# A change to a kernel

A Trainium2 kernel in raw Bass. Each change is traced through the code before it is run; then its result is given, and at the end why.

## The inputs

From the reference program:

~~~python
D_MODEL = 1024
BATCH = 1
SEQ = 256
DEPTH = 2
D_MIX = D_MODEL
N_DIRS = 2
DN_HEADS = 4
DN_DK = 128
DN_DV = 128
DN_KEY = DN_HEADS * DN_DK
DN_VAL = DN_HEADS * DN_DV
DN_CONV = 5
DN_CHUNK = 64
HY_WIDTH = D_MIX - DN_VAL
HY_ORDER = 2
HY_SHORT = 3
HY_EMB = 33
HY_FILTER_HIDDEN = 64
HY_DIRS = 2
HY_FAST_DECAY_PCT = 0.3
HY_SLOW_DECAY_PCT = 1.5
HY_DECAY_TARGET = 1e-2
D_FF = 2816
RMS_EPS = 1e-6
_O_Q = DN_KEY
_O_K = 2 * DN_KEY
_O_V = _O_K + DN_VAL
_O_Z = _O_V + DN_VAL
_O_B = _O_Z + N_DIRS * DN_HEADS
_O_A = _O_B + N_DIRS * DN_HEADS
D_IN = _O_A + 3 * HY_WIDTH
IN_SPLITS = (_O_Q, _O_K, _O_V, _O_Z, _O_B, _O_A)
DA_HEADS = 4
DA_QK_DIM = 64
DA_V_DIM = 2 * DA_QK_DIM
RET_HEADS = 4
RET_QK_DIM = 64
RET_V_DIM = 64
RET_CHUNK = 128
SC_WIDTH = 256
SC_GROUPS = 4
CONV_W = 3
REL_BUCKETS = 32
REL_MAX_DIST = 128
ROPE_THETA = 10000.0
Q_BLOCK = 128
EPS = 1e-6
N_BRANCH = 3
DA_QK_W = DA_HEADS * 2 * DA_QK_DIM
DA_V_W = DA_HEADS * DA_V_DIM
RET_QK_W = RET_HEADS * RET_QK_DIM
def setup_inputs(seed=0):
    out = dict(first_inputs(seed))
    for name, value in second_inputs(seed + 1).items():
        if name != "x":
            out[name + "_2"] = value
    return out
def setup_inputs(seed=0):
    import zlib
    import numpy as np
    out = dict(_drawn_inputs(seed))
    spreads = {}
    factors = {'dn_norm': 3.93,
     'hy_f_freq': 8.0,
     'hy_norm': 2.749,
     'ffn2_norm': 4.392,
     'b_gate_2': 8.0,
     'da_q_norm_g_2': 4.211,
     'da_k_norm_g_2': 4.69,
     'da_subln_g_2': 4.041,
     'ret_norm_g_2': 5.753,
     'sc_conv_b_2': 6.973,
     'ffn_conv_b_2': 7.08}
    for name, (base, spread) in spreads.items():
        noise = np.random.default_rng([zlib.crc32(name.encode()), seed]).standard_normal(out[name].shape)
        drawn = base * np.exp(spread * noise) if base else spread * noise
        out[name] = __import__('jax').numpy.asarray(drawn.astype(out[name].dtype))
    for name, factor in factors.items():
        out[name] = (out[name] * factor).astype(out[name].dtype)
    return out
~~~

## The kernel

This version passes the check below. Parts that the changes do not touch are left out, as marked.

~~~python
import math
from contextlib import ExitStack
import numpy as np
import concourse.bass as bass
import concourse.mybir as mybir
F32 = mybir.dt.float32
F32R = mybir.dt.float32r
I32 = mybir.dt.int32
F16 = mybir.dt.float16
ALU = mybir.AluOpType
ACT = mybir.ActivationFunctionType
AX_X = mybir.AxisListType.X
P = 128
D = 1024
L = 256
RB = L // P
KC = D // P
DEPTH = 2
FF = 2816
NF = FF // P
EPS = 1e-6
KB = 1024
HEADS, DIRS, DN = 4, 2, 512
HYW, EMB, HID = 512, 33, 64
CONV1, CONV_HY = 5, 3
D_IN = 4 * DN + 2 * DIRS * HEADS + 3 * HYW
COL_BA = 4 * DN
COL_HY = COL_BA + 2 * DIRS * HEADS
LEVELS = 7
DA_W, RET_W, SC_W = 512, 256, 256
IN2 = 3 * DA_W + 4 * RET_W + 3 * SC_W + 3 * D
BUCKETS, MAX_DIST = 32, 128
HK = 384
MASKED = -1e30
RAW, SLOTS = 3, 4
HALF = 1024
AHEAD = 3
def kinds1():
    ffn = ["A"] * (2 * NF) + ["B"] * NF
    return ffn + ["A"] * 28 + ["B"] * 8 + ffn
def kinds2():
    return ["A"] * 50 + ["B"] * 16 + ["A"] * (2 * NF) + ["B"] * NF
# ... lines 43 to 45 left out
def constants():
# ... lines 47 to 64 left out
            a = (i // s % 2 == 0) & (j // s == i // s + 1)
            lev.append(a if d == 0 else a.T)
    c["masks"] = np.concatenate([neg, np.stack(lev, 1)], 1).astype(np.float16)
    t, f = np.arange(L, dtype=f8)[:, None], np.arange(L, dtype=f8)[None, :]
    th = 2 * math.pi / (2 * L)
    nyq = np.where(f == 0, np.cos(math.pi * t), 0)
    def six(tt, sign, nq):
        co, si = np.cos(th * tt * f), -sign * np.sin(th * tt * f)
        si[:, 0] = 0
        con = co.copy()
        con[:, 0] = nq
        sin_n = si.copy()
        sin_n[:, 0] = nq
        return [co[:, :P], co[:, P:], si[:, :P], si[:, P:], con[:, :P], sin_n[:, :P]]
    fwd = np.stack(six(t, 1, np.cos(math.pi * t[:, 0])), 1)
    bwd = np.stack(six(t + 1, -1, np.cos(math.pi * (t[:, 0] + 1))), 1)
    bwd[L - 1] = 0
    inv_re = np.cos(th * f.T * t.T) * np.where(f.T == 0, 1, 2) / (2 * L)
    inv_im = -np.sin(th * f.T * t.T) * 2 / (2 * L)
    inv_im[0] = np.cos(math.pi * t[:, 0]) / (2 * L)
    inv = np.concatenate([inv_re, inv_im], 0)
    lay = lambda a: a.reshape(a.shape[0] // P, P, -1).transpose(1, 0, 2)
    c["dft"] = np.concatenate([lay(fwd).reshape(P, -1), lay(bwd[:, :5]).reshape(P, -1),
                               lay(inv).reshape(P, -1)], 1).astype(np.float32)
    tt = np.linspace(0.0, 1.0, L)[:, None]
    bands = (EMB - 1) // 2
    ang = (2 * math.pi / L) * t * np.linspace(1e-4, bands - 1, bands)[None]
    c["feats"] = np.concatenate([tt, np.cos(ang), -np.sin(ang)], 1).T.astype(np.float32).copy()
    deltas = np.abs(np.linspace(math.log(1e-2) / 1.5, math.log(1e-2) / 0.3, HYW))
    c["decay"] = lay(np.exp(-tt * deltas)).astype(np.float32)
    inv_f = 10000.0 ** (-np.arange(32, dtype=f8) / 32)
    an = inv_f[np.arange(P) % 32][:, None] * np.arange(L)[None]
    co, si = np.cos(an), np.sin(an)
    c["rotary"] = np.stack([co, si, co / 8, si / 8], 1).astype(np.float32)
    lg = np.log(1.0 - 2.0 ** (-5.0 - np.arange(4)))
    dm = np.zeros((P, 4, 3 * P))
    for h in range(4):
        dg = np.where(j >= i, np.exp(lg[h] * np.maximum(j - i, 0)), 0)
        dm[:, h] = np.concatenate([dg, np.exp(lg[h] * (P + j - i)), dg], 1)
    c["retdecay"] = dm.astype(np.float32)
    n = np.arange(L)
    half = BUCKETS // 2
    large = half + (np.log(np.maximum(n, 1) / half) / math.log(MAX_DIST / half) * (BUCKETS - half)).astype(int)
    bucket = np.where(n < half, n, np.minimum(large, BUCKETS - 1))
    oh = np.zeros((BUCKETS, HK))
# ... lines 110 to 115 left out
    def __init__(self, sem, per, start=0):
        self.sem, self.per, self.start = sem, per, start
    def due(self, l, k):
        return l * self.per + (self.start + k)
class Chain:
    def __init__(self, sem, start, per):
        self.sem, self.start, self.per, self.n = sem, start, per, 0
    def step(self, l):
        self.n += 1
        return l * self.per + (self.start + self.n)
def emit(nc, ins, out, count):
    steps = {}
    with ExitStack() as ctx:
        def sem(name):
            return ctx.enter_context(nc.semaphore(name))
        def sb(name, shape, dt=F32):
            return ctx.enter_context(nc.sbuf_tensor(name, shape, dt))
        def psum(name, shape):
            return ctx.enter_context(nc.psum_tensor(name, shape, F32))
# ... lines 135 to 145 left out
        cols = sb("cols", [P, P])
# ... lines 147 to 160 left out
        ARENA = 107 * KB
        slab = sb("slab", [P, ARENA // 4])
        at0 = nc.sbuf_base - ARENA
        def at(name, kb, shape, dt=F32):
            n = 4 * int(np.prod(shape[1:]))
            assert kb * KB + n <= ARENA, name
            return nc.alloc_sbuf_tensor_at(name, shape, dt, offset=at0 + int(kb * KB))
        hT_hi = at("hT_hi", 0, [P, NF, L], F32R)
        hT_lo = at("hT_lo", 22, [P, NF, L], F32R)
        sg = at("sg", 44, [P, 2, L])
        hfull = at("hfull", 46, [P, 2, L])
        xn = at("xn", 87, [P, RB, D])
        gconv = at("gconv", 48, [P, 2, L])
        spec = at("spec", 0, [P, 2, 5, HYW])
        filt = at("filt", 20, [P, RB, 4, HYW])
        qkvT = at("qkvT", 20, [P, 12, L])
        zT = at("zT", 32, [P, 4, L])
        hyT = at("hyT", 36, [P, 12, L])
        Ysp = at("Ysp", 36, [P, 4, HYW])
        ytmp = at("ytmp", 44, [P, 2, HYW])
        dft = at("dft", 48, [P, 3840])
        dft_f = dft[:, 0:1536].rearrange("p (r b f) -> p r b f", r=RB, b=6)
        dft_b = dft[:, 1536:2816].rearrange("p (r b f) -> p r b f", r=RB, b=5)
        dft_i = dft[:, 2816:3840].rearrange("p (b t) -> p b t", b=4)
        wfilt = at("wfilt", 63, [HID, 4 * HYW])
        decay = at("decay", 71, [P, RB, HYW])
        hynat = at("hynat", 63, [P, RB, 3, HYW])
        featsT = at("featsT", 99.0, [EMB, L])
        fw = at("fw", 100.0, [HID, 4, HID])
        hdn = at("hdn", 101.0, [HID, L])
        farg = at("farg", 102.0, [HID, 2, L])
        skip = at("skip", 83, [P, 2, HYW])
        zz = at("zz", 103, [P, RB, HYW])
        knat = at("knat", 75, [P, RB, HEADS, P])
        vnat = at("vnat", 79, [P, RB, HEADS, P])
        sq = at("sq", 87, [P, 8, L])
        rr = at("rr", 95, [P, 8, L])
        attnT = at("attnT", 83, [P, 4, 4, P])
        DT = at("DT", 91, [P, 4, 4, P])
        MT = at("MT", 0, [P, 4, 4, P])
        T = at("T", 8, [P, 4, 4, P])
        U = at("U", 36, [P, 4, 4, P])
        Pp = at("Pp", 63, [P, 4, 4, P])
        Mm = at("Mm", 99, [P, 4, 4, P])
        qdecT = at("qdecT", 44, [P, 2, 4, P])
# ... lines 206 to 239 left out
        psA = psum("psA", [P, 4, 512])
        psB = psum("psB", [P, 4, 512])
        def pair(name, per1, per2, start=0, between=0):
            h = sem(name)
            return (Signal(h, per1, start), Signal(h, per2, start + DEPTH * per1 + between))
# ... lines 245 to 260 left out
        out_stored = sem("out_stored")
        n_ss = pair("norm_squares", 6, 4, between=2)
        n_xn = pair("norm_scaled", 12, 8, start=1, between=4)
        n_tp = pair("norm_turned", 12, 8)
        n_hi = pair("norm_hi", 12, 8)
        n_lo = pair("norm_lo", 12, 8)
        f_conv = pair("ffn_conv", 0, NF)
        f_act = pair("ffn_silu", 2 * NF, NF)
        f_prod = pair("ffn_product", 2 * NF, NF)
        f_hi = pair("ffn_hi", 2 * NF, NF)
        f_lo = pair("ffn_lo", 2 * NF, NF)
        def one_stack(per):
            return {k: Signal(sem(k), n) for k, n in per.items()}
        NPAR1, NPAR2 = 20, 14
        s1 = one_stack(dict(
            cols_tp=1, cols=1, wba=1, mlp_mm=3, mlp_arg=3, mlp_sin=3, filt_mm=8, filt=8, spec_mm=10, spec=10,
            conv=24, qkv_silu=12, z_silu=4, ba_mm=1, hy_turned=6, hy_nat=6,
            z_mm=8, y_spec=4, inv_mm=4, zz=4, hy_ss=2, hy_zn=1, hy_back=2, y_hi=5, y_lo=5,
            qk_sq=1, qk_mm=1, qk_root=1, qk_norm=1, kv_turned=4, kv_nat=4,
            g_arg=1, g_exp=1, g_sum=1, g_ln=1, g_ready=1, g_cum=1, g_col=1, g_decays=1, g_neg=1,
            row_mm=4, row_arg=4, row_exp=4, q_exp=2, q_dec=2, kk_mm=1, attn=4, mt=4,
            masked=28, p_mm=28, p_copy=24, tp_mm=24, t_new=24, u_tp=20, u_act=20, u_dve=8,
            v1_mm=2, v1=2, k_dec=2, s_mm=2, s_copy=2, ks_mm=2, rest=2, v2_mm=2, v2=2, o_mm=2,
            o_sq=1, o_ss=1, o_root=1, o_y=1))
        s2 = one_stack(dict(
            cols2_tp=1, cols2=1, lam_sum=1, lam_exp=1, lam=1, ev_act=38, ev_dve=9, rg_sig=2, sc_y=1,
            a_sq=1, a_mm=1, a_root=1, a_qk=1, rot_mm=1, rot=1, sc_mm=8, sc_max=8, sc_exp=8, sc_a=4,
            a_turned=4, a_copy=4, oa_mm=2, oa_sq=1, oa_ss=1, oa_root=1, oa_y=1,
            rs_mm=4, rs_dec=4, or_mm=1, or_sq=1, or_ss=1, or_root=1, or_y=1,
            o_hi=3, o_lo=3, br=24, yb_hi=8, yb_lo=8))
        def chain(name):
            h = sem(name)
            n1, n2, mid = count.get(name, (1, 1, 0))
            return (Chain(h, 0, n1), Chain(h, DEPTH * n1 + mid, n2), Chain(h, DEPTH * n1, 0))
        act_chain, dve_chain = chain("act_chain"), chain("dve_chain")
        def raw_half(s, kind):
            u = raw[:, (s // 2) % RAW, :]
            if kind == "A":
                return u.rearrange("p (c n) -> p c n", c=KC)[:, :, (s % 2) * P:(s % 2 + 1) * P]
            return u[:, (s % 2) * HALF:(s % 2 + 1) * HALF]
        def split_half(t, s, kind):
            v = t[:, s % SLOTS, :]
            return v.rearrange("p (c n) -> p c n", c=KC) if kind == "A" else v
        def product(o, a_hi, a_lo, b_hi, b_lo, start, stop, skip=False):
            nc.tensor.matmul(o, a_lo, b_hi, start=start, stop=False, skip_group_check=skip)
            nc.tensor.matmul(o, a_hi, b_lo, start=False, stop=False, skip_group_check=skip)
            return nc.tensor.matmul(o, a_hi, b_hi, start=False, stop=stop, skip_group_check=skip)
        def layer(ap, l):
            v = ap[bass.ds(l, 1)]
            return v.rearrange("o a -> (o a)") if len(ap.shape) == 2 else v.rearrange("o a b -> (o a) b")
        scratch = nc.dram_tensor("bias_rows", (4, HK), F32, kind="Internal").ap()
        block = ctx.enter_context(nc.Block())
        @block.sync
        def _(sp):
            def unit(l, st, u, src):
                sp.wait_ge(lo_done[st].sem, lo_done[st].due(l, 2 * u + 2 - 2 * RAW))
                dst = raw[:, u % RAW, :].rearrange("p (c n) -> p c n", c=src.shape[1])
                sp.dma_start(dst, src).then_inc(raw_loaded[u % RAW][st].sem, 16)
            def columns(w, l, c0):
                return w[bass.ds(l, 1), :, c0:c0 + 2 * P].rearrange("o (c p) n -> p (o c) n", p=P)
            def two_rows(w, l, r0):
                return w[bass.ds(l, 1), r0:r0 + 2 * P, :].rearrange("o (c p) n -> p (o c) n", p=P)
            def param(dst, src):
                sp.dma_start(dst, src).then_inc(param_loaded, 16)
            def load_gain(st, l, q, w):
                sp.wait_ge(n_xn[st].sem, n_xn[st].due(l, 4 * q))
                sp.dma_start(gain[:, :], layer(w, l).partition_broadcast(P)).then_inc(gain_loaded[st].sem, 16)
            def ffn_units(st, l, u0, wg, wu, wd, up0=0, next_gain=None):
                for j in range(NF // 2):
                    unit(l, st, u0 + 2 * j, columns(wg, l, 2 * P * j))
                    unit(l, st, u0 + 2 * j + 1, columns(wu, l, up0 + 2 * P * j))
                    if st == 0 and u0 == 0 and j == 0:
                        layer_params1(l)
                    if next_gain is not None and j == 4:
                        load_gain(st, l, 1, next_gain)
                for j in range(NF // 2):
                    unit(l, st, u0 + NF + j, two_rows(wd, l, 2 * P * j))
# ... lines 338 to 412 left out
        def _(act):
            A = nc.scalar.activation
            def round_half(st, l, n):
                kinds = (KIND1, KIND2)[st]
                if n >= len(kinds):
                    return
                if n % 2 == 0:
                    arrived = raw_loaded[n // 2 % RAW][st]
                    act.wait_ge(arrived.sem, arrived.due(l, 16 * (n // 2 // RAW + 1)))
                act.wait_ge(half_used[st].sem, half_used[st].due(l, n + 1 - SLOTS))
                A(split_half(w_hi, n, kinds[n]), raw_half(n, kinds[n]), ACT.Copy).then_inc(hi_done[st].sem, 1)
            def root(l, ch, dst, src, scale, bias):
                A(dst, src, ACT.Ln, scale=scale, bias=bias).then_inc(ch.sem, 1)
                act.wait_ge(ch.sem, ch.step(l))
                return A(dst, dst, ACT.Exp, scale=-0.5)
            def norm_stats(st, l, x0):
                for rb in range(RB):
                    act.wait_ge(x_ready[st].sem, x_ready[st].due(l, x0 + 2 * (rb + 1)))
                    A(xn[:, rb, :], x[:, rb, :], ACT.Square, accum_out=ss[:, rb:rb + 1]).then_inc(n_ss[st].sem, 1)
            def norm_out(st, l, q):
                for i in range(4):
                    act.wait_ge(n_tp[st].sem, n_tp[st].due(l, 4 * q + i + 1))
                    A(xT_hi[:, 2 * i:2 * i + 2, :], psA[:, i, :].rearrange("p (c n) -> p c n", c=2),
                      ACT.Copy).then_inc(n_hi[st].sem, 1)
# ... lines 437 to 443 left out
                            A(sg[:, i, :], psA[:, i, 0:L], ACT.Silu).then_inc(f_act[st].sem, 1)
                        else:
                            act.wait_ge(f_conv[st].sem, f_conv[st].due(l, NF * f + n + 1))
                            A(sg[:, i, :], gconv[:, i, :], ACT.Silu).then_inc(f_act[st].sem, 1)
                    for i in range(2):
                        n = 2 * j + i
                        round_half(st, l, s0 + 4 * j + 2 + i + AHEAD)
                        act.wait_ge(f_prod[st].sem, f_prod[st].due(l, NF * f + n + 1))
                        A(hT_hi[:, n, :], hfull[:, i, :], ACT.Copy).then_inc(f_hi[st].sem, 1)
                    if st == 0 and f == 0 and j in (2, 4, 6):
                        mlp_sin(l, j // 2 - 1)
                for k in range(NF):
                    round_half(st, l, s0 + 2 * NF + k + AHEAD)
            def mlp_sin(l, k):
                act.wait_ge(s1["mlp_arg"].sem, s1["mlp_arg"].due(l, k + 1))
                A(hdn[:, :], farg[:, 0, :], ACT.Sin).then_inc(s1["mlp_sin"].sem, 1)
            def stack1_mixer(l):
                ch = act_chain[0]
                g = lambda a, b: small[:, a:b]
                for k in range(10):
                    act.wait_ge(s1["spec_mm"].sem, s1["spec_mm"].due(l, k + 1))
                    A(spec[:, k // 5, k % 5, :], psA[:, k % 4, :], ACT.Copy).then_inc(s1["spec"].sem, 1)
                norm_out(0, l, 1)
                for i in range(28):
                    round_half(0, l, 66 + i + AHEAD)
                    if i < 12:
                        act.wait_ge(s1["conv"].sem, s1["conv"].due(l, i + 1))
                        A(qkvT[:, i, :], qkvT[:, i, :], ACT.Silu).then_inc(s1["qkv_silu"].sem, 1)
                    if i >= 24:
                        act.wait_ge(half_used[0].sem, half_used[0].due(l, 66 + i + 1))
                        A(zT[:, i - 24, :], psA[:, i % 4, 0:L], ACT.Silu).then_inc(s1["z_silu"].sem, 1)
# ... lines 475 to 480 left out
                for b in range(4):
                    if b % 2 == 0:
                        act.wait_ge(s1["hy_back"].sem, s1["hy_back"].due(l, b // 2 + 1))
                    A(xT_hi[:, 4 + b, :], psA[:, b // 2, (b % 2) * L:(b % 2 + 1) * L], ACT.Copy,
                      scale=cols[:, 109 + b:110 + b]).then_inc(s1["y_hi"].sem, 1)
                act.wait_ge(s1["qkv_silu"].sem, s1["qkv_silu"].due(l, 12))
                A(sq[:, :, :], qkvT[:, 0:8, :], ACT.Square).then_inc(s1["qk_sq"].sem, 1)
# ... lines 488 to 533 left out
            def stack2_mixer(l):
# ... lines 535 to 539 left out
                for i in range(50):
# ... lines 541 to 555 left out
                    elif i >= 26:
                        act.wait_ge(half_used[1].sem, half_used[1].due(l, i + 1))
                        A(gates[:, i - 26, :], ps, ACT.Sigmoid, bias=cols[:, 12 + i - 26:13 + i - 26]).then_inc(done, 1)
                act.wait_ge(s2["ev_act"].sem, s2["ev_act"].due(l, 38))
                A(sq2[:, :, :], qkT[:, :, :], ACT.Square).then_inc(s2["a_sq"].sem, 1)
# ... lines 561 to 620 left out
        def _(pool):
            pool.sem_inc(lo_done[0].sem, 2 * RAW)
            pool.dma_start(masks[:, :, :], ins["c_masks"]).then_inc(tables_loaded, 16)
            pool.dma_start(dft[:, :], ins["c_dft"]).then_inc(tables_loaded, 16)
            pool.wait_ge(bias_row, 1)
            pool.dma_start(scratch, brow[:, :]).then_inc(bias_stored, 16)
# ... lines 627 to 636 left out
        def _(dve):
            V = nc.vector
            def inverse_root(l, ch, dst, total, scale):
                as_int = dst.bitcast(I32)
                V.tensor_scalar(nv, total, scale, EPS, ALU.mult, ALU.add).then_inc(ch.sem, 1)
                dve.wait_ge(ch.sem, ch.step(l))
                V.tensor_scalar(as_int, nv.bitcast(I32), 1, None, ALU.logical_shift_right).then_inc(ch.sem, 1)
# ... lines 644 to 647 left out
                for k in range(3):
# ... lines 649 to 651 left out
                    dve.wait_ge(ch.sem, ch.step(l))
                    V.scalar_tensor_tensor(dst, ny, 1.5, dst, ALU.add, ALU.mult).then_inc(ch.sem, 1)
                    dve.wait_ge(ch.sem, ch.step(l))
            def norm_scale(st, l, q):
                dve.wait_ge(n_ss[st].sem, n_ss[st].due(l, 2 * q + 2))
                inverse_root(l, dve_chain[st], rstd, ss, 1.0 / D)
                dve.wait_ge(gain_loaded[st].sem, gain_loaded[st].due(l, 16 * (q + 1)))
                for c in range(2):
                    v = slice(c * 512, (c + 1) * 512)
                    for rb in range(RB):
                        V.scalar_tensor_tensor(xn[:, rb, v], x[:, rb, v], rstd[:, rb:rb + 1], gain[:, v],
                                               ALU.mult, ALU.mult).then_inc(n_xn[st].sem, 1)
            def norm_rest(st, l, q):
                for i in range(4):
                    dve.wait_ge(n_hi[st].sem, n_hi[st].due(l, 4 * q + i + 1))
                    v = xT_hi[:, 2 * i:2 * i + 2, :].bitcast(F32)
                    V.tensor_tensor(xT_lo[:, 2 * i:2 * i + 2, :], psA[:, i, :].rearrange("p (c n) -> p c n", c=2), v,
                                    ALU.subtract).then_inc(n_lo[st].sem, 1)
            def add_to_x(st, l, s, scale):
                dve.wait_ge(half_used[st].sem, half_used[st].due(l, s + 1))
                for rb in range(RB):
                    for c in range(2):
                        v = x[:, rb, c * 512:(c + 1) * 512]
                        V.scalar_tensor_tensor(v, psB[:, 2 * rb + c, :], scale, v, ALU.mult, ALU.add)\
                            .then_inc(x_ready[st].sem, 1)
            def ffn(st, l, f, s0):
                ch = dve_chain[st]
                def convolve(n, i):
                    dve.wait_ge(half_used[st].sem, half_used[st].due(l, s0 + 4 * (n // 2) + i + 1))
                    ps, o = psA[:, i, 0:L], gconv[:, i, :]
                    c = lambda k: cols[:, 36 + k * NF + n:37 + k * NF + n]
                    V.tensor_scalar(o, ps, c(2), cols[:, 102 + n:103 + n], ALU.mult, ALU.add).then_inc(ch.sem, 1)
                    dve.wait_ge(ch.sem, ch.step(l))
                    V.scalar_tensor_tensor(o[:, 1:L], ps[:, 0:L - 1], c(1), o[:, 1:L], ALU.mult, ALU.add).then_inc(ch.sem, 1)
                    dve.wait_ge(ch.sem, ch.step(l))
                    V.scalar_tensor_tensor(o[:, 2:L], ps[:, 0:L - 2], c(0), o[:, 2:L], ALU.mult, ALU.add)\
                        .then_inc(f_conv[st].sem, 1)
# ... lines 689 to 695 left out
                        dve.wait_ge(f_act[st].sem, f_act[st].due(l, NF * f + n + 1))
                        if n >= 2:
                            dve.wait_ge(f_lo[st].sem, f_lo[st].due(l, NF * f + n - 1))
                        V.tensor_tensor(hfull[:, i, :], sg[:, i, :], psA[:, 2 + i, 0:L], ALU.mult).then_inc(f_prod[st].sem, 1)
                    for i in range(2):
                        n = 2 * j + i
                        dve.wait_ge(f_hi[st].sem, f_hi[st].due(l, NF * f + n + 1))
                        V.tensor_tensor(hT_lo[:, n, :], hfull[:, i, :], hT_hi[:, n, :].bitcast(F32), ALU.subtract)\
                            .then_inc(f_lo[st].sem, 1)
                    if st == 0 and f == 0:
                        if j == 0:
                            columns_of_rows(l)
                        if j in (2, 4, 6):
                            mlp_argument(l, j // 2 - 1)
            def columns_of_rows(l):
                dve.wait_ge(s1["cols_tp"].sem, s1["cols_tp"].due(l, 1))
                V.tensor_copy(cols[:, 0:117], psB[:, 2, 0:117]).then_inc(s1["cols"].sem, 1)
            def mlp_argument(l, k):
                ch = dve_chain[0]
                dve.wait_ge(s1["mlp_mm"].sem, s1["mlp_mm"].due(l, k + 1))
                a, n = farg[:, 0, :], farg[:, 1, :]
                big = 12582912.0
                c1 = 6.28125
                c2 = float(np.float32(np.round((2 * math.pi - c1) * 2 ** 20) / 2 ** 20))
                c3 = float(np.float32(2 * math.pi - c1 - c2))
                V.tensor_scalar(a, psB[0:HID, 3, 0:L], cols[0:HID, 113 + k:114 + k],
                                                cols[0:HID, 116:117], ALU.add, ALU.mult).then_inc(ch.sem, 1)
                dve.wait_ge(ch.sem, ch.step(l))
                V.tensor_scalar(n, a, 1 / (2 * math.pi), big, ALU.mult, ALU.add).then_inc(ch.sem, 1)
                dve.wait_ge(ch.sem, ch.step(l))
                V.tensor_scalar(n, n, big, None, ALU.subtract).then_inc(ch.sem, 1)
                dve.wait_ge(ch.sem, ch.step(l))
                for c in (c1, c2, c3):
                    V.scalar_tensor_tensor(a, n, -c, a, ALU.mult, ALU.add).then_inc(ch.sem, 1)
                    dve.wait_ge(ch.sem, ch.step(l))
                pi = float(np.nextafter(np.float32(math.pi), np.float32(0)))
                V.tensor_scalar(a, a, pi, -pi, ALU.min, ALU.max).then_inc(s1["mlp_arg"].sem, 1)
            def filters(l):
                for k in range(8):
                    dve.wait_ge(s1["filt_mm"].sem, s1["filt_mm"].due(l, k + 1))
                    V.tensor_tensor(filt[:, k // 4, k % 4, :], psA[:, k % 4, :], decay[:, k // 4, :], ALU.mult)\
                        .then_inc(s1["filt"].sem, 1)
            def stack1_projections(l):
                ch = dve_chain[0]
                for i in range(24):
                    dve.wait_ge(half_used[0].sem, half_used[0].due(l, 66 + i + 1))
                    ps = psA[:, i % 4, 0:L]
                    if i < 12:
                        o = qkvT[:, i, :]
                        w = [cols[:, k * 12 + i:k * 12 + i + 1] for k in range(CONV1)]
                        V.tensor_scalar(o, ps, w[2], None, ALU.mult).then_inc(ch.sem, 1)
                        dve.wait_ge(ch.sem, ch.step(l))
                    else:
                        b = i - 12
                        o = hyT[:, b, :]
                        w = [cols[:, 60 + k * 12 + b:61 + k * 12 + b] for k in range(CONV_HY)]
                        V.tensor_scalar(o, ps, w[1], cols[:, 96 + b:97 + b], ALU.mult, ALU.add).then_inc(ch.sem, 1)
                        dve.wait_ge(ch.sem, ch.step(l))
                    taps = [k - len(w) // 2 for k in range(len(w)) if k != len(w) // 2]
                    for t in taps:
                        a, z = max(0, -t), L - max(0, t)
                        ins_ = V.scalar_tensor_tensor(o[:, a:z], ps[:, a + t:z + t], w[t + len(w) // 2], o[:, a:z],
                                                      ALU.mult, ALU.add)
                        if t == taps[-1]:
                            ins_.then_inc(s1["conv"].sem, 1)
                        else:
                            ins_.then_inc(ch.sem, 1)
                            dve.wait_ge(ch.sem, ch.step(l))
            def hyena(l):
                ch = dve_chain[0]
                for o in range(2):
                    src = (hynat[:, :, 0, :], zz[:, :, :])[o]
                    for b in range(2):
# ... lines 769 to 783 left out
                        dve.wait_ge(ch.sem, ch.step(l))
                        V.tensor_tensor(Ysp[:, 2 + b, :], Ysp[:, 2 + b, :], ytmp[:, 1, :], ALU.add).then_inc(s1["y_spec"].sem, 1)
                    for rb in range(RB):
                        V.tensor_tensor(ytmp[:, rb, :], src[:, rb, :], skip[:, o, :], ALU.mult).then_inc(ch.sem, 1)
                        dve.wait_ge(ch.sem, ch.step(l))
                        dve.wait_ge(s1["inv_mm"].sem, s1["inv_mm"].due(l, 2 * o + rb + 1))
                        V.tensor_tensor(ytmp[:, rb, :], ytmp[:, rb, :], psB[:, 1 + rb, :], ALU.add).then_inc(ch.sem, 1)
                        dve.wait_ge(ch.sem, ch.step(l))
                        V.tensor_tensor(zz[:, rb, :], ytmp[:, rb, :], hynat[:, rb, 1 + o, :], ALU.mult).then_inc(s1["zz"].sem, 1)
# ... lines 793 to 797 left out
                for b in range(4):
                    dve.wait_ge(s1["y_hi"].sem, s1["y_hi"].due(l, b // 2 * 2 + 2))
                    V.scalar_tensor_tensor(xT_lo[:, 4 + b, :], psA[:, b // 2, (b % 2) * L:(b % 2 + 1) * L],
                                           cols[:, 109 + b:110 + b], xT_hi[:, 4 + b, :].bitcast(F32),
                                           ALU.mult, ALU.subtract).then_inc(s1["y_lo"].sem, 1)
            def deltanet(l):
                ch = dve_chain[0]
# ... lines 805 to 807 left out
                for rb in range(RB):
                    V.tensor_tensor(g(16 + 8 * rb, 24 + 8 * rb), ba[:, rb, 8:16], g(8, 16), ALU.add).then_inc(ch.sem, 1)
                    dve.wait_ge(ch.sem, ch.step(l))
                V.scalar_tensor_tensor(g(32, 48), g(16, 32), -1.0, g(16, 32), ALU.mult, ALU.max).then_inc(s1["g_arg"].sem, 1)
                dve.wait_ge(s1["g_exp"].sem, s1["g_exp"].due(l, 1))
                V.tensor_scalar(g(64, 80), g(48, 64), 1.0, None, ALU.add).then_inc(s1["g_sum"].sem, 1)
                dve.wait_ge(s1["g_sum"].sem, s1["g_sum"].due(l, 1))
                V.tensor_scalar(g(96, 112), g(64, 80), 1.0, None, ALU.subtract).then_inc(ch.sem, 1)
                dve.wait_ge(ch.sem, ch.step(l))
                V.tensor_tensor(g(96, 112), g(48, 64), g(96, 112), ALU.subtract).then_inc(ch.sem, 1)
                dve.wait_ge(ch.sem, ch.step(l))
                V.reciprocal(g(112, 128), g(64, 80)).then_inc(ch.sem, 1)
# ... lines 820 to 822 left out
                dve.wait_ge(s1["g_ln"].sem, s1["g_ln"].due(l, 1))
                V.tensor_tensor(g(128, 144), g(128, 144), g(80, 96), ALU.add).then_inc(ch.sem, 1)
                dve.wait_ge(ch.sem, ch.step(l))
                V.scalar_tensor_tensor(g(128, 144), g(16, 32), 0.0, g(128, 144), ALU.max, ALU.add).then_inc(ch.sem, 1)
                dve.wait_ge(ch.sem, ch.step(l))
                for rb in range(RB):
                    V.scalar_tensor_tensor(g(152 + 8 * rb, 160 + 8 * rb), g(280, 288), -1.0,
                                                           g(128 + 8 * rb, 136 + 8 * rb), ALU.mult, ALU.mult).then_inc(ch.sem, 1)
                    dve.wait_ge(ch.sem, ch.step(l))
                V.tensor_scalar(g(168, 184), g(168, 184), 1.0, None, ALU.add).then_inc(ch.sem, 1)
                dve.wait_ge(ch.sem, ch.step(l))
                V.reciprocal(g(184, 200), g(168, 184)).then_inc(s1["g_ready"].sem, 1)
# ... lines 835 to 838 left out
                dve.wait_ge(ch.sem, ch.step(l))
                V.tensor_tensor(g(216, 232), psB[:, 0, 16:32], g(200, 216), ALU.subtract).then_inc(s1["g_decays"].sem, 1)
                dve.wait_ge(tables_loaded, 32)
                for k in range(4):
# ... lines 843 to 869 left out
                for b in range(LEVELS):
# ... lines 871 to 880 left out
                    for k in range(4):
                        if b == 0:
                            dve.wait_ge(s1["masked"].sem, s1["masked"].due(l, k + 1))
                            V.tensor_tensor(U[:, k, :, :], wide(ident), Mm[:, k, :, :], ALU.subtract).then_inc(s1["u_dve"].sem, 1)
                            dve.wait_ge(s1["p_mm"].sem, s1["p_mm"].due(l, k + 1))
                            V.tensor_tensor(T[:, k, :, :], wide(ident), four(psA[:, k, :]), ALU.subtract).then_inc(s1["t_new"].sem, 1)
                        elif b < LEVELS - 1:
                            dve.wait_ge(s1["tp_mm"].sem, s1["tp_mm"].due(l, 4 * (b - 1) + k + 1))
                            V.tensor_tensor(T[:, k, :, :], T[:, k, :, :], four(psB[:, k, :]), ALU.subtract).then_inc(s1["t_new"].sem, 1)
                        else:
                            dve.wait_ge(s1["tp_mm"].sem, s1["tp_mm"].due(l, 4 * (b - 1) + k + 1))
                            V.tensor_tensor(U[:, k, :, :], U[:, k, :, :], four(psB[:, k, :]), ALU.subtract).then_inc(s1["u_dve"].sem, 1)
                idx = lambda d, c, h: 8 * c + 4 * d + h
                for d in range(DIRS):
# ... lines 895 to 918 left out
                dve.wait_ge(s1["o_root"].sem, s1["o_root"].due(l, 1))
                V.scalar_tensor_tensor(orr[:, :, :], orr[:, :, :], cols[:, 108:109], zT[:, :, :], ALU.mult, ALU.mult).then_inc(ch.sem, 1)
                dve.wait_ge(ch.sem, ch.step(l))
                V.tensor_tensor(oy[:, :, :], orr[:, :, :], psA[:, 0:2, :].rearrange("p a (b n) -> p (a b) n", b=2), ALU.mult)\
                    .then_inc(s1["o_y"].sem, 1)
                dve.wait_ge(s1["y_hi"].sem, s1["y_hi"].due(l, 5))
                V.tensor_tensor(xT_lo[:, 0:4, :], oy[:, :, :], xT_hi[:, 0:4, :].bitcast(F32), ALU.subtract).then_inc(s1["y_lo"].sem, 1)
            def stack2_mixer(l):
                ch = dve_chain[1]
                g = lambda a, b: small[:, a:b]
                dve.wait_ge(s2["cols2_tp"].sem, s2["cols2_tp"].due(l, 1))
                V.tensor_copy(cols[:, 0:124], psB[:, 0, 0:124]).then_inc(s2["cols2"].sem, 1)
                dve.wait_ge(param_loaded, l * (16 * NPAR2) + 16 * (DEPTH * NPAR1 + NPAR2))
                lp = g(0, 256).rearrange("p (a b n) -> p a b n", a=2, b=2)
                lq = g(256, 384).rearrange("p (a n) -> p a n", a=2)
                V.tensor_tensor(lq, lp[:, :, 0, :], lp[:, :, 1, :], ALU.mult).then_inc(ch.sem, 1)
                dve.wait_ge(ch.sem, ch.step(l))
                V.tensor_reduce(stat[:, 26:28], lq, AX_X, ALU.add).then_inc(s2["lam_sum"].sem, 1)
                dve.wait_ge(s2["lam_exp"].sem, s2["lam_exp"].due(l, 1))
                V.tensor_tensor(stat[:, 30:31], stat[:, 29:30], stat[:, 28:29], ALU.subtract).then_inc(ch.sem, 1)
                dve.wait_ge(ch.sem, ch.step(l))
                V.tensor_tensor(stat[:, 30:31], stat[:, 30:31], stat[:, 24:25], ALU.subtract).then_inc(ch.sem, 1)
                dve.wait_ge(ch.sem, ch.step(l))
                dve.wait_ge(s2["cols2"].sem, s2["cols2"].due(l, 1))
                V.tensor_tensor(stat[:, 31:32], cols[:, 3:4], stat[:, 25:26], ALU.mult).then_inc(ch.sem, 1)
                dve.wait_ge(ch.sem, ch.step(l))
                done = s2["ev_dve"].sem
# ... lines 946 to 963 left out
                for b in range(2):
                    w = lambda k: cols[:, 4 + 2 * k + b:5 + 2 * k + b]
                    o, v = sco[:, b, :], scx[:, b, :]
                    V.tensor_scalar(o, v, w(2), cols[:, 10 + b:11 + b], ALU.mult, ALU.add).then_inc(ch.sem, 1)
                    dve.wait_ge(ch.sem, ch.step(l))
                    V.scalar_tensor_tensor(o[:, 1:L], v[:, 0:L - 1], w(1), o[:, 1:L], ALU.mult, ALU.add).then_inc(ch.sem, 1)
                    dve.wait_ge(ch.sem, ch.step(l))
                    V.scalar_tensor_tensor(o[:, 2:L], v[:, 0:L - 2], w(0), o[:, 2:L], ALU.mult, ALU.add).then_inc(ch.sem, 1)
                    dve.wait_ge(ch.sem, ch.step(l))
                    ins_ = V.tensor_tensor(o, o, scb[:, b, :], ALU.mult)
# ... lines 974 to 1012 left out
                dve.wait_ge(s2["o_hi"].sem, s2["o_hi"].due(l, 1))
                V.tensor_tensor(xT_lo[:, 6:8, :], sco[:, :, :], xT_hi[:, 6:8, :].bitcast(F32), ALU.subtract).then_inc(s2["o_lo"].sem, 1)
                for h in range(4):
                    dve.wait_ge(s2["rs_mm"].sem, s2["rs_mm"].due(l, h + 1))
# ... lines 1017 to 1020 left out
                dve.wait_ge(s2["o_hi"].sem, s2["o_hi"].due(l, 2))
                V.tensor_tensor(xT_lo[:, 0:4, :], rr2[:, 0:4, :], xT_hi[:, 0:4, :].bitcast(F32), ALU.subtract).then_inc(s2["o_lo"].sem, 1)
                dve.wait_ge(s2["or_root"].sem, s2["or_root"].due(l, 1))
                V.scalar_tensor_tensor(rr2[:, 4:6, :], rr2[:, 4:6, :], cols[:, 2:3], rg[:, :, :], ALU.mult, ALU.mult).then_inc(ch.sem, 1)
                dve.wait_ge(ch.sem, ch.step(l))
                V.tensor_tensor(rr2[:, 4:6, :], rr2[:, 4:6, :], psA[:, 0, :].rearrange("p (b n) -> p b n", b=2), ALU.mult).then_inc(s2["or_y"].sem, 1)
                dve.wait_ge(s2["o_hi"].sem, s2["o_hi"].due(l, 3))
                V.tensor_tensor(xT_lo[:, 4:6, :], rr2[:, 4:6, :], xT_hi[:, 4:6, :].bitcast(F32), ALU.subtract).then_inc(s2["o_lo"].sem, 1)
                for r in range(3):
                    dve.wait_ge(half_used[1].sem, half_used[1].due(l, (53, 55, 57)[r] + 1))
                    for n in range(KC):
                        ps = (psA, psB)[n // 4][:, n % 4, 0:L]
                        if r == 0:
                            V.tensor_tensor(yacc[:, n, :], gates[:, n, :], ps, ALU.mult).then_inc(s2["br"].sem, 1)
                        else:
                            V.tensor_tensor(ytm[:, n % 2, :], gates[:, 8 * r + n, :], ps, ALU.mult).then_inc(ch.sem, 1)
                            dve.wait_ge(ch.sem, ch.step(l))
                            V.tensor_tensor(yacc[:, n, :], yacc[:, n, :], ytm[:, n % 2, :], ALU.add).then_inc(s2["br"].sem, 1)
                for n in range(KC):
                    dve.wait_ge(s2["yb_hi"].sem, s2["yb_hi"].due(l, n + 1))
                    V.tensor_tensor(yT_lo[:, n, :], yacc[:, n, :], yT_hi[:, n, :].bitcast(F32), ALU.subtract).then_inc(s2["yb_lo"].sem, 1)
            V.memset(rows[:, :], 0.0)
            for col, value in ((eps, EPS), (eps64, 64 * EPS), (eps128, 128 * EPS)):
                ins_ = V.memset(col, value)
            ins_.then_inc(setup, 1)
            V.memset(brow[:, L:HK], MASKED)
            dve.wait_ge(bias_mm, 1)
            V.tensor_copy(brow[:, 0:L], psB[0:4, 0, 0:L]).then_inc(bias_row, 1)
            dve.wait_ge(x_loaded, 16)
            dve.sem_inc(x_ready[0].sem, 4)
            dve.sem_inc(n_xn[0].sem, 1)
            with dve.Fori(0, DEPTH) as l:
                norm_scale(0, l, 0)
                norm_rest(0, l, 0)
                dve.wait_ge(param_loaded, l * (16 * NPAR1) + 16 * NPAR1)
                V.tensor_copy(wba_hi[:, :, :], w_ba[:, :, :]).then_inc(dve_chain[0].sem, 1)
                dve.wait_ge(dve_chain[0].sem, dve_chain[0].step(l))
                V.tensor_tensor(wba_lo[:, :, :], w_ba[:, :, :], wba_hi[:, :, :].bitcast(F32), ALU.subtract).then_inc(s1["wba"].sem, 1)
                ffn(0, l, 0, 0)
                add_to_x(0, l, 65, 0.5)
# ... lines 1061 to 1091 left out
        def _(pe):
            M = nc.tensor.matmul
            def turn_x(st, l, q):
                for i in range(4):
                    if i % 2 == 0:
                        pe.wait_ge(n_xn[st].sem, n_xn[st].due(l, 4 * q + 2 + i))
                    for kc in (2 * i, 2 * i + 1):
                        for rb in range(RB):
                            c = (kc % 2) * L + rb * P
                            ins_ = nc.tensor.transpose(psA[:, i, c:c + P], xn[:, rb, kc * P:(kc + 1) * P], ident)
                    ins_.then_inc(n_tp[st].sem, 1)
            def project_T(st, l, s, o, q=None):
                pe.wait_ge(lo_done[st].sem, lo_done[st].due(l, s + 1))
                hi, lo = split_half(w_hi, s, "A"), split_half(w_lo, s, "A")
                for kc in range(KC):
                    if q is not None and kc % 2 == 0:
                        pe.wait_ge(n_lo[st].sem, n_lo[st].due(l, 4 * q + kc // 2 + 1))
                    ins_ = product(o, hi[:, kc, :], lo[:, kc, :], xT_hi[:, kc, :], xT_lo[:, kc, :], kc == 0, kc == KC - 1)
                ins_.then_inc(half_used[st].sem, 1)
            def project_two(st, l, s, o):
                pe.wait_ge(lo_done[st].sem, lo_done[st].due(l, s + 2))
                two = lambda w: w[:, s % SLOTS:s % SLOTS + 2, :].rearrange("p s (c n) -> p s c n", c=KC)
                hi, lo = two(w_hi), two(w_lo)
                for rb in range(RB):
                    t = slice(rb * P, (rb + 1) * P)
                    for kc in range(KC):
                        ins_ = product(o[:, rb * L:(rb + 1) * L], xT_hi[:, kc, t], xT_lo[:, kc, t], hi[:, :, kc, :], lo[:, :, kc, :],
                                       kc == 0, kc == KC - 1)
                ins_.then_inc(half_used[st].sem, 2)
# ... lines 1121 to 1144 left out
                        project_T(st, l, s0 + 4 * j + 2 + i, psA[:, 2 + i, 0:L])
                    if st == 0 and f == 0:
                        if j == 0:
                            turn_rows1(l)
                        if j in (1, 3, 5):
                            mlp(l, j // 2)
                into_x(st, l, s0 + 2 * NF, hT_hi, hT_lo, f_lo[st], NF * f)
            def turn_rows1(l):
                pe.wait_ge(param_loaded, l * (16 * NPAR1) + 16 * NPAR1)
                nc.tensor.transpose(psB[:, 2, 0:117], rows[0:117, :], ident[0:117, 0:117]).then_inc(s1["cols_tp"].sem, 1)
            def mlp(l, k):
                if k == 0:
                    pe.wait_ge(s1["cols"].sem, s1["cols"].due(l, 1))
                else:
                    pe.wait_ge(s1["mlp_sin"].sem, s1["mlp_sin"].due(l, k))
                n, rhs = (EMB, featsT[:, :]) if k == 0 else (HID, hdn[:, :])
                M(psB[:, 3, 0:L], fw[0:n, k:k + 2, :].rearrange("p a b -> p (a b)"), rhs, start=True, stop=True)\
                    .then_inc(s1["mlp_mm"].sem, 1)
            def filters(l):
                pe.wait_ge(s1["mlp_sin"].sem, s1["mlp_sin"].due(l, 3))
                for k in range(8):
                    if k >= 4:
                        pe.wait_ge(s1["filt"].sem, s1["filt"].due(l, k - 3))
                    rb, n = k // 4, k % 4
                    M(psA[:, n, :], hdn[:, rb * P:(rb + 1) * P], wfilt[:, n * HYW:(n + 1) * HYW], start=True, stop=True)\
                        .then_inc(s1["filt_mm"].sem, 1)
                pe.wait_ge(tables_loaded, 32)
                for k in range(10):
                    o, b = k // 5, k % 5
                    pe.wait_ge(s1["filt"].sem, s1["filt"].due(l, 8))
                    if k >= 4:
                        pe.wait_ge(s1["spec"].sem, s1["spec"].due(l, k - 3))
                    for n, (table, d) in enumerate(((dft_f, 0), (dft_b, 1))):
                        for rb in range(RB):
                            ins_ = M(psA[:, k % 4, :], table[:, rb, b, :], filt[:, rb, 2 * d + o, :],
                                     start=(n == 0 and rb == 0), stop=(n == 1 and rb == 1))
                    ins_.then_inc(s1["spec_mm"].sem, 1)
                pe.wait_ge(s1["spec"].sem, s1["spec"].due(l, 10))
            def stack1_projections(l):
                for i in range(28):
                    if 4 <= i < 28:
                        pe.wait_ge(s1["conv"].sem, s1["conv"].due(l, i - 3))
                    project_T(0, l, 66 + i, psA[:, i % 4, 0:L], 1 if i == 0 else None)
                    if i == 11:
                        pe.wait_ge(s1["wba"].sem, s1["wba"].due(l, 1))
                        for rb in range(RB):
                            t = slice(rb * P, (rb + 1) * P)
                            for kc in range(KC):
                                ins_ = product(psB[:, 0, 16 * rb:16 * rb + 16], xT_hi[:, kc, t], xT_lo[:, kc, t],
                                               wba_hi[:, kc, :], wba_lo[:, kc, :], kc == 0, kc == KC - 1)
                        ins_.then_inc(s1["ba_mm"].sem, 1)
                pe.wait_ge(s1["conv"].sem, s1["conv"].due(l, 24))
                for k in range(6):
                    if k >= 3:
                        pe.wait_ge(s1["hy_nat"].sem, s1["hy_nat"].due(l, k - 2))
                    for b in range(4):
                        ins_ = nc.tensor.transpose(psB[:, 1 + k % 3, b * P:(b + 1) * P],
                                                   hyT[:, 4 * (k // 2) + b, (k % 2) * P:(k % 2 + 1) * P], ident)
                    ins_.then_inc(s1["hy_turned"].sem, 1)
# ... lines 1204 to 1448 left out
_INS = ["x", "ffn1_norm", "ffn1_w_gate", "ffn1_w_up", "ffn1_w_down", "mix_norm", "w_in", "dn_conv", "dn_a_log",
# ... lines 1450 to 1455 left out
def kernel(**inputs):
# ... lines 1457 to 1462 left out
    for last in (False, True):
        nc = bacc.Bacc("TRN2", target_bir_lowering=False, num_devices=1)
        ins = {n: nc.dram_tensor("in_" + n, a.shape, mybir.dt.from_np(a.dtype), kind="ExternalInput").ap()
               for n, a in arrays.items()}
        out = nc.dram_tensor("out_x", (1, L, D), F32, kind="ExternalOutput").ap()
# ... lines 1468 to 1471 left out
~~~

## The check

Each version is built for the chip and then run in the instruction-level simulator with its race detector on. The run must end, and the outputs must be finite and agree with the reference within bounds. A version can fail by a data race, a semaphore race, a deadlock, NaN or inf, wrong values, a read of memory that it has not written, or a refusal by the build. The simulator fills memory that was never written with NaN and refuses most reads of bytes that still belong to an earlier tile.

## Change 1, to the kernel above

~~~diff
--- before.py
+++ after.py
@@ -77,21 +77,19 @@
         sin_n[:, 0] = nq
         return [co[:, :P], co[:, P:], si[:, :P], si[:, P:], con[:, :P], sin_n[:, :P]]
     fwd = np.stack(six(t, 1, np.cos(math.pi * t[:, 0])), 1)
-    bwd = np.stack(six(t + 1, -1, np.cos(math.pi * (t[:, 0] + 1))), 1)
-    bwd[L - 1] = 0
     inv_re = np.cos(th * f.T * t.T) * np.where(f.T == 0, 1, 2) / (2 * L)
     inv_im = -np.sin(th * f.T * t.T) * 2 / (2 * L)
     inv_im[0] = np.cos(math.pi * t[:, 0]) / (2 * L)
     inv = np.concatenate([inv_re, inv_im], 0)
     lay = lambda a: a.reshape(a.shape[0] // P, P, -1).transpose(1, 0, 2)
-    c["dft"] = np.concatenate([lay(fwd).reshape(P, -1), lay(bwd[:, :5]).reshape(P, -1),
-                               lay(inv).reshape(P, -1)], 1).astype(np.float32)
+    c["dft"] = np.concatenate([lay(fwd).reshape(P, -1), lay(inv).reshape(P, -1)], 1).astype(np.float32)
     tt = np.linspace(0.0, 1.0, L)[:, None]
     bands = (EMB - 1) // 2
     ang = (2 * math.pi / L) * t * np.linspace(1e-4, bands - 1, bands)[None]
     c["feats"] = np.concatenate([tt, np.cos(ang), -np.sin(ang)], 1).T.astype(np.float32).copy()
     deltas = np.abs(np.linspace(math.log(1e-2) / 1.5, math.log(1e-2) / 0.3, HYW))
-    c["decay"] = lay(np.exp(-tt * deltas)).astype(np.float32)
+    dec = np.exp(-tt * deltas)
+    c["decay"] = lay(np.stack([dec, np.roll(dec, 1, 0)], 1)).reshape(P, RB, DIRS, HYW).astype(np.float32)
     inv_f = 10000.0 ** (-np.arange(32, dtype=f8) / 32)
     an = inv_f[np.arange(P) % 32][:, None] * np.arange(L)[None]
     co, si = np.cos(an), np.sin(an)
@@ -178,16 +176,16 @@
         hyT = at("hyT", 36, [P, 12, L])
         Ysp = at("Ysp", 36, [P, 4, HYW])
         ytmp = at("ytmp", 44, [P, 2, HYW])
-        dft = at("dft", 48, [P, 3840])
+        dft = at("dft", 48, [P, 2560])
         dft_f = dft[:, 0:1536].rearrange("p (r b f) -> p r b f", r=RB, b=6)
-        dft_b = dft[:, 1536:2816].rearrange("p (r b f) -> p r b f", r=RB, b=5)
-        dft_i = dft[:, 2816:3840].rearrange("p (b t) -> p b t", b=4)
+        dft_i = dft[:, 1536:2560].rearrange("p (b t) -> p b t", b=4)
         wfilt = at("wfilt", 63, [HID, 4 * HYW])
-        decay = at("decay", 71, [P, RB, HYW])
+        decay = at("decay", 71, [P, RB, DIRS, HYW])
+        even = at("even", 36, [P, RB, 2, HYW])
         hynat = at("hynat", 63, [P, RB, 3, HYW])
         featsT = at("featsT", 99.0, [EMB, L])
         fw = at("fw", 100.0, [HID, 4, HID])
-        hdn = at("hdn", 101.0, [HID, L])
+        hdn = at("hdn", 105.0, [HID, L + 1])
         farg = at("farg", 102.0, [HID, 2, L])
         skip = at("skip", 83, [P, 2, HYW])
         zz = at("zz", 103, [P, RB, HYW])
@@ -273,7 +271,7 @@
             return {k: Signal(sem(k), n) for k, n in per.items()}
         NPAR1, NPAR2 = 20, 14
         s1 = one_stack(dict(
-            cols_tp=1, cols=1, wba=1, mlp_mm=3, mlp_arg=3, mlp_sin=3, filt_mm=8, filt=8, spec_mm=10, spec=10,
+            cols_tp=1, cols=1, wba=1, mlp_mm=3, mlp_arg=3, mlp_sin=3, filt_mm=8, filt=8, even=4, odd=4, spec_mm=10, spec=10,
             conv=24, qkv_silu=12, z_silu=4, ba_mm=1, hy_turned=6, hy_nat=6,
             z_mm=8, y_spec=4, inv_mm=4, zz=4, hy_ss=2, hy_zn=1, hy_back=2, y_hi=5, y_lo=5,
             qk_sq=1, qk_mm=1, qk_root=1, qk_norm=1, kv_turned=4, kv_nat=4,
@@ -456,7 +454,7 @@
                     round_half(st, l, s0 + 2 * NF + k + AHEAD)
             def mlp_sin(l, k):
                 act.wait_ge(s1["mlp_arg"].sem, s1["mlp_arg"].due(l, k + 1))
-                A(hdn[:, :], farg[:, 0, :], ACT.Sin).then_inc(s1["mlp_sin"].sem, 1)
+                A(hdn[:, 1:L + 1], farg[:, 0, :], ACT.Sin).then_inc(s1["mlp_sin"].sem, 1)
             def stack1_mixer(l):
                 ch = act_chain[0]
                 g = lambda a, b: small[:, a:b]
@@ -708,6 +706,7 @@
                         if j in (2, 4, 6):
                             mlp_argument(l, j // 2 - 1)
             def columns_of_rows(l):
+                V.memset(hdn[:, 0:1], 0.0)
                 dve.wait_ge(s1["cols_tp"].sem, s1["cols_tp"].due(l, 1))
                 V.tensor_copy(cols[:, 0:117], psB[:, 2, 0:117]).then_inc(s1["cols"].sem, 1)
             def mlp_argument(l, k):
@@ -733,8 +732,15 @@
             def filters(l):
                 for k in range(8):
                     dve.wait_ge(s1["filt_mm"].sem, s1["filt_mm"].due(l, k + 1))
-                    V.tensor_tensor(filt[:, k // 4, k % 4, :], psA[:, k % 4, :], decay[:, k // 4, :], ALU.mult)\
+                    V.tensor_tensor(filt[:, k // 4, k % 4, :], psA[:, k % 4, :], decay[:, k // 4, k % 4 // 2, :], ALU.mult)\
                         .then_inc(s1["filt"].sem, 1)
+                for k in range(4):
+                    rb, o = k // 2, k % 2
+                    dve.wait_ge(s1["filt"].sem, s1["filt"].due(l, 4 * rb + 4))
+                    f, b = filt[:, rb, o, :], filt[:, rb, 2 + o, :]
+                    V.tensor_tensor(even[:, rb, o, :], f, b, ALU.add).then_inc(s1["even"].sem, 1)
+                    dve.wait_ge(s1["even"].sem, s1["even"].due(l, k + 1))
+                    V.tensor_tensor(b, f, b, ALU.subtract).then_inc(s1["odd"].sem, 1)
             def stack1_projections(l):
                 ch = dve_chain[0]
                 for i in range(24):
@@ -1157,7 +1163,7 @@
                     pe.wait_ge(s1["cols"].sem, s1["cols"].due(l, 1))
                 else:
                     pe.wait_ge(s1["mlp_sin"].sem, s1["mlp_sin"].due(l, k))
-                n, rhs = (EMB, featsT[:, :]) if k == 0 else (HID, hdn[:, :])
+                n, rhs = (EMB, featsT[:, :]) if k == 0 else (HID, hdn[:, 1:L + 1])
                 M(psB[:, 3, 0:L], fw[0:n, k:k + 2, :].rearrange("p a b -> p (a b)"), rhs, start=True, stop=True)\
                     .then_inc(s1["mlp_mm"].sem, 1)
             def filters(l):
@@ -1166,18 +1172,18 @@
                     if k >= 4:
                         pe.wait_ge(s1["filt"].sem, s1["filt"].due(l, k - 3))
                     rb, n = k // 4, k % 4
-                    M(psA[:, n, :], hdn[:, rb * P:(rb + 1) * P], wfilt[:, n * HYW:(n + 1) * HYW], start=True, stop=True)\
+                    t0 = rb * P + (1 if n < 2 else 0)
+                    M(psA[:, n, :], hdn[:, t0:t0 + P], wfilt[:, n * HYW:(n + 1) * HYW], start=True, stop=True)\
                         .then_inc(s1["filt_mm"].sem, 1)
                 pe.wait_ge(tables_loaded, 32)
                 for k in range(10):
                     o, b = k // 5, k % 5
-                    pe.wait_ge(s1["filt"].sem, s1["filt"].due(l, 8))
+                    pe.wait_ge(s1["odd"].sem, s1["odd"].due(l, 4))
                     if k >= 4:
                         pe.wait_ge(s1["spec"].sem, s1["spec"].due(l, k - 3))
-                    for n, (table, d) in enumerate(((dft_f, 0), (dft_b, 1))):
-                        for rb in range(RB):
-                            ins_ = M(psA[:, k % 4, :], table[:, rb, b, :], filt[:, rb, 2 * d + o, :],
-                                     start=(n == 0 and rb == 0), stop=(n == 1 and rb == 1))
+                    for rb in range(RB):
+                        src = filt[:, rb, 2 + o, :] if b in (2, 3) else even[:, rb, o, :]
+                        ins_ = M(psA[:, k % 4, :], dft_f[:, rb, b, :], src, start=(rb == 0), stop=(rb == RB - 1))
                     ins_.then_inc(s1["spec_mm"].sem, 1)
                 pe.wait_ge(s1["spec"].sem, s1["spec"].due(l, 10))
             def stack1_projections(l):
~~~

### Trace

1. The hunks, in order.
- `constants`: `bwd` goes; `c["dft"]` holds `fwd` and `inv`; `c["decay"]` becomes [P, RB, 2, HYW], with a copy rolled by one row.
- Layout: `dft` shrinks to 2560 columns, `dft_i` moves to 1536; `decay` doubles; `even` is new at 36 KiB; `hdn` moves to 105 KiB with L + 1 columns.
- Semaphores: `even=4`, `odd=4`.
- ScalarE `mlp_sin`: writes `hdn[:, 1:L + 1]`.
- VectorE `columns_of_rows`: new `V.memset(hdn[:, 0:1], 0.0)`.
- VectorE `filters`: decay index `k % 4 // 2`; new sum and difference loop.
- TensorE `mlp`: reads `hdn[:, 1:L + 1]`.
- TensorE `filters`: offset `t0`; waits on `odd`; two matmuls per spectrum block.

2. Does the arithmetic survive? The old backward table used time t+1: cosine cos(θ(t+1)f), sine +sin(θ(t+1)f), row 255 zero. Let B'[s] = B[s−1] and B'[0] = 0. Cosine blocks then give Σ cos(θsf)(F+B')[s], and sine blocks give Σ −sin(θsf)(F−B')[s].
- s runs 0..255, so B[255] drops, as `bwd[L - 1] = 0` did.
- The Nyquist column cos(π(t+1)) becomes cos(πs), the forward one.
- Blocks b = 0, 1, 4 are cosine and read `even`; b = 2, 3 are sine and read `filt[:, rb, 2 + o, :]`, which holds f − b. The indices agree.

3. The shift. `hdn` column c holds time c−1.
- n = 0, 1: rb=0 gives t0=1, columns 1..128, times 0..127; rb=1 gives t0=129, columns 129..256.
- n = 2, 3: rb=0 gives t0=0, the zero column plus times 0..126; rb=1 gives columns 128..255, times 127..254.
- `np.roll(dec, 1, 0)[s]` = dec[s−1]; row 0 takes the finite dec[255], which multiplies zero.
- `lay` of the [256, 2, 512] stack gives [P, 2, 1024], which reshapes to [P, RB, 2, 512]. `k % 4 // 2` runs 0,0,1,1.
The values match the old ones up to rounding, provided column 0 is zero.

4. Space, in bytes per partition.
- `dft`: 10240 bytes, 48–58 KiB; 1536 + 1024 = 2560 matches the constant.
- `hdn`: 107520 + 1028 = 108548 ≤ ARENA 109568, so the assert holds. It clears `farg` (102–104 KiB) and `fw` (100–101 KiB), and lies inside `zz` (103–107 KiB) and `Mm` (99–107 KiB).
- `decay`: 8192 bytes, 71–79 KiB; the new part overlaps `knat` (75–79 KiB).
- `even`: 8192 bytes, 36–44 KiB, directly after `filt` (20–36 KiB). It overlaps `hT_lo` (22–44 KiB), `hyT`, `Ysp` and `U`.

5. Is `even` clear of its neighbours? It is written after `filt` ≥ 4, which follows `filt_mm` on TensorE. The PSUM page states that matmuls start and complete in program order, so earlier matmul reads of `hT_lo` are complete; `filt` already relies on that position. The later writer of `hyT` waits `half_used`, which TensorE raises only after `pe.wait_ge(s1["spec"].sem, ... 10)`. That wait follows every read of `even`. The call order lies in left-out lines.

6. The new VectorE loop, layer 0.
- k=0: wait `filt` ≥ 4; add → `even`=1; wait `even` ≥ 1; subtract in place → `odd`=1.
- k=1: `filt` ≥ 4; `even`=2, `odd`=2.
- k=2, 3: `filt` ≥ 8; `even` and `odd` end at 4.
Layer 1 adds 4 to each, since `per` is 4. The wait on `even` separates the add's read of `b` from the subtract's write. One engine increments each semaphore. All operands are fp32 SBUF starting at partition 0.

7. The replaced TensorE wait. `filt` ≥ 8 also freed `psA` banks 0–3 from VectorE reads. `odd` ≥ 4 comes after the wait on `filt` ≥ 8 and on `even` ≥ 4, so it implies both. For k ≥ 4 the `spec` wait stays. `start=(rb == 0)` opens each group on a whole 512-column bank. No cycle arises: `filt_mm` → `filt` → `even` → `odd` → `spec_mm`.

8. The decay load now covers 75–79 KiB. Its DMA sits in `layer_params1`, which is left out, as are its waits and the last read of `knat`. The call is printed: after the units of j == 0, behind waits on `lo_done` of the new layer. Nothing printed shows a conflict.

9. The memset's neighbours. `V.memset(hdn[:, 0:1], 0.0)` has no `then_inc`. Before it on VectorE stands the `hT_lo` subtract of j=0; after it come the `cols_tp` wait and the copy that increments `cols`. Against earlier users of 105 KiB in layer 1 (`Mm`, `zz` of layer 0), the waits on `f_act` and `f_hi` of the new layer precede it, and those engines have passed layer 0. ScalarE writes columns 1..256 only, bytes disjoint from column 0.

10. What orders the memset before its reader? The reader is `M(psA[:, n, :], hdn[:, t0:t0 + P], ...)` at k=2, rb=0, t0=0. TensorE waits `mlp_sin` ≥ 3 ← ScalarE waits `mlp_arg` ≥ 3 ← the last `tensor_scalar` of `mlp_argument(l, 2)`, issued at j=6. TensorE also waited `cols` ≥ 1, raised by the instruction right after the memset. Both chains start from later VectorE instructions, not from the memset.

11. Does a later instruction's completion cover it? The PSUM page calls the VectorE queue strict FIFO and says engine-attached increments fire on completion. The VectorE page warns that a same-engine read directly after a write can be stale, and states that one intervening VectorE operation removes that. Between the memset and the `mlp_arg` increment lie the `cols` copy, the FFN products of j=1..6 and three `mlp_argument` chains, each waiting on completed VectorE results. The write has landed long before k=2 reads it. How the race detector credits an instruction without its own increment, the Trainium skill does not say.

12. Is column 0 overwritten between write and read? The other tensors written over byte 107520 are `zz` (hyena) and `Mm` (deltanet). `zz` depends on `inv_mm`, downstream of `spec`. `Mm` is written in left-out lines of the mixer. The memset repeats each layer at j == 0, so layer 1 gets a fresh zero under the name `hdn`.

13. `mlp` for k=1, 2 reads `hdn[:, 1:257]`: 256 columns, 4-byte offset, element-aligned, after `mlp_sin` ≥ k. The output shape is unchanged.

14. Weighing. No printed line gives a certain fault: the algebra, counts, sizes and PSUM hand-offs agree. The riskiest new access is TensorE's read of `hdn[:, 0:P]` against the memset without an increment; `pe.wait_ge(s1["mlp_sin"].sem, s1["mlp_sin"].due(l, 3))` closes it through `mlp_arg`. Second is the wider `decay` load over `knat`, whose waits are left out. If the version fails, a data race at one of these is likeliest. The forecast is a pass.

Verdict before the run: it passes the check (chance of passing: 70 in 100).

### Result

The version passed the check.

## Why change 1 passed

A near version read memory that it had not written, or went out of bounds:

~~~text
RuntimeError: Attempt to read data for sbuf tensor hdn_69 (id: 45) accessed memory that's potentially conflicting with
  - Mm_83 (line 165, 
~~~

From that version to this one:

~~~diff
--- before.py
+++ after.py
@@ -707,4 +707,5 @@
                             mlp_argument(l, j // 2 - 1)
             def columns_of_rows(l):
+                V.memset(hdn[:, 0:1], 0.0)
                 dve.wait_ge(s1["cols_tp"].sem, s1["cols_tp"].due(l, 1))
                 V.tensor_copy(cols[:, 0:117], psB[:, 2, 0:117]).then_inc(s1["cols"].sem, 1)
@@ -1046,5 +1047,4 @@
                     V.tensor_tensor(yT_lo[:, n, :], yacc[:, n, :], yT_hi[:, n, :].bitcast(F32), ALU.subtract).then_inc(s2["yb_lo"].sem, 1)
             V.memset(rows[:, :], 0.0)
-            V.memset(hdn[:, 0:1], 0.0)
             for col, value in ((eps, EPS), (eps64, 64 * EPS), (eps128, 128 * EPS)):
                 ins_ = V.memset(col, value)
~~~

The weakest place is column 0 of `hdn`. The backward filters use `t0 = rb * P + (1 if n < 2 else 0)`, so at k=2, rb=0 TensorE reads `hdn[:, 0:128]`. `mlp_sin` writes only `hdn[:, 1:L + 1]`, so the memset is the sole writer of that column.

`hdn` starts at byte 107520, inside `Mm` (101376 to 109568) and `zz` (105472 to 109568).

In the near version the memset stood once in the setup, after `V.memset(rows[:, :], 0.0)` and before the layer loop. The message reports a read of `hdn_69` on memory "potentially conflicting with" `Mm_83`. The part printed, which is cut off, names neither the reading instruction nor the layer. The read is likely this matmul in layer 1, after layer 0 wrote `Mm` over those bytes.

The rule comes from the stated check and the message: most reads of bytes that still belong to an earlier tile are refused. Those bytes would also hold `Mm` data.

This version places `V.memset(hdn[:, 0:1], 0.0)` in `columns_of_rows(l)`, called at j == 0 of every layer. TensorE reads the column after `pe.wait_ge(s1["mlp_sin"].sem, s1["mlp_sin"].due(l, 3))`, which follows `mlp_arg`, raised later on VectorE. The unchanged kernel needed no memset: `mlp_sin` rewrote all of `hdn[:, :]`.

On a chip. No chip run of this version is shown, and a pass in the simulator leaves that open.

The trace in hindsight. Step 12 decided it: it saw `Mm` and `zz` over byte 107520 and that the memset repeats each layer, the line the near version lacked. Steps 10 and 11 closed the ordering. One clause of step 8 is false: the waits before `layer_params1(l)` are not on `lo_done` of the new layer's halves. `unit` waits `lo_done[st].due(l, 2 * u + 2 - 2 * RAW)`, which for u = 0 and 1 is k = -4 and -2, so they reach only into the last halves of the layer before. The other steps hold as far as the printed lines show.

The run settles two doubts for the simulator only: the race detector accepted the memset without `then_inc` (step 11), and the wider `decay` load over `knat` raised no race (step 8).

Steps 5, 8, 9 and 12 rested on left-out lines: the call order, `layer_params1`, the last reads of `Mm` and `zz`, and the writer of `Mm`.

To carry over. When a change adds a constant padding column to a tensor that shares arena bytes with others inside a layer loop, list every tensor covering that byte. Check that the constant is rewritten on each trip, after those writers and before its read.
